# A change to a kernel

A Trainium2 kernel in raw Bass. Each change is traced through the code before it is run; then its result is given, and at the end why.

## The inputs

From the reference program:

~~~python
D_MODEL = 1024
BATCH = 1
SEQ = 1024
DEPTH = 1
DEC_BATCH = 8
DEC_SEQ = 1
PAST_LEN = 8192
PAGE_SIZE = 128
D_MIX = 2 * D_MODEL
D_SSD = D_MIX // 2
SSD_HEAD_DIM = 64
SSD_HEADS = D_SSD // SSD_HEAD_DIM
SSD_STATE = 128
SSD_GROUPS = 2
CONV_K = 4
SSD_CONV_DIM = D_SSD + 2 * SSD_GROUPS * SSD_STATE
D_MLSTM = D_MIX - D_SSD
MLSTM_HEADS = 4
MLSTM_DK = D_MLSTM // MLSTM_HEADS
MLSTM_DV = D_MLSTM // MLSTM_HEADS
CHUNK = 128
PEER_HEADS = 8
PEER_NKEYS = 128
PEER_EXPERTS = PEER_NKEYS * PEER_NKEYS
PEER_DKEY = 256
PEER_TOPK = 16
PEER_BLOCK = 256
ALPHA = (2.0 * DEPTH) ** 0.25
BETA = (8.0 * DEPTH) ** -0.25
LN_EPS = 1e-5
IN_SPLITS = (D_SSD, SSD_CONV_DIM, SSD_HEADS, D_MLSTM, D_MLSTM, D_MLSTM, MLSTM_HEADS, MLSTM_HEADS)
IN_COLS = sum(IN_SPLITS)
kernel_name = 'hybrid_ssd_mlstm_peer_step'
~~~

The reference program's inputs, by name, type and shape:

~~~text
x_prompt: float32 [1, 1024, 1024]
x_sample: float32 [8, 1, 1024]
state_ssd: float32 [1, 8, 16, 64, 128]
state_ssd_conv: float32 [1, 8, 3, 1536]
state_mlstm_c: float32 [1, 8, 4, 256, 256]
state_mlstm_n: float32 [1, 8, 4, 256]
state_mlstm_m: float32 [1, 8, 4]
state_mlstm_conv: float32 [1, 8, 3, 1024]
w_in: float32 [1, 1024, 5656]
conv_ssd_w: float32 [1, 4, 1536]
conv_ssd_b: float32 [1, 1536]
dt_bias: float32 [1, 16]
a_log: float32 [1, 16]
d_skip: float32 [1, 16]
ssd_norm_g: float32 [1, 1024]
conv_m_w: float32 [1, 4, 1024]
conv_m_b: float32 [1, 1024]
w_mq: float32 [1, 4, 256, 256]
w_mk: float32 [1, 4, 256, 256]
b_igate: float32 [1, 4]
b_fgate: float32 [1, 4]
mlstm_norm_g: float32 [1, 4, 256]
w_out: float32 [1, 2048, 1024]
ln1_g: float32 [1, 1024]
ln1_b: float32 [1, 1024]
peer_wq: float32 [1, 1024, 2048]
peer_keys: float32 [1, 8, 2, 128, 128]
peer_u: float32 [1, 16384, 1024]
peer_v: float32 [1, 16384, 1024]
ln2_g: float32 [1, 1024]
ln2_b: float32 [1, 1024]
~~~

## The kernel

This version passes the check below. Parts that the changes do not touch are left out, as marked.

~~~python
import concourse.bass as bass
from concourse import mybir
from concourse.alu_op_type import AluOpType as ALU
from contextlib import ExitStack
import numpy as np
P = 128
D = 1024
KD = D // P
SEQ = 1024
CH = 128
NCH = SEQ // CH
NSMP = 8
# ... lines 13 to 19 left out
PH, NK, TOPK = 8, 128, 16
# ... lines 21 to 26 left out
ALPHA = 2.0 ** 0.25
# ... lines 28 to 31 left out
NB = 4
class Chain:
    def __init__(self, eng, sem, base=0, plain=None):
        self.eng, self.sem, self.base, self.plain, self.n = eng, sem, base, plain, 0
    def link(self, ins):
        ins.then_inc(self.sem, 1)
        self.n += 1
        self.eng.wait_ge(self.sem, self.base + self.n)
# ... lines 40 to 53 left out
def free(eng, sem, value):
    if not isinstance(value, int) or value > 0:
        eng.wait_ge(sem, value)
def build(nc, a, o):
# ... lines 58 to 70 left out
    with top:
        phase_sems = []
        def sem(name):
            phase_sems.append(nc.alloc_semaphore(name=name))
            return phase_sems[-1]
# ... lines 76 to 79 left out
        PB = top.enter_context(nc.psum_tensor("PB", [P, 8, 512], f32))
        ident = top.enter_context(nc.sbuf_tensor("ident", [P, P], f32))
        def two(b):
            return PB[:, b:b + 2, :].rearrange("p a n -> p (a n)")
        with ExitStack() as ctx:
            def sb(name, shape, dt=f32):
                return ctx.enter_context(nc.sbuf_tensor(name, shape, dt))
# ... lines 87 to 386 left out
        s_wo = [nc.alloc_semaphore(name=f"w_out{n}") for n in range(4)]
        with ExitStack() as late:
            wo = late.enter_context(nc.sbuf_tensor("wo", [P, 16, D], f32))
# ... lines 390 to 397 left out
def build_scan(nc, a, o, ctx, sem, PB, ident, two, wo, s_wo, mt0, cht_d, chs_d, tok_d, rows_d, rows_s_d, bc_d, mixt_d):
# ... lines 399 to 401 left out
    V, S, G, T = nc.vector, nc.scalar, nc.gpsimd, nc.tensor
    B = NSMP
    def sb(name, shape, dt=f32):
        return ctx.enter_context(nc.sbuf_tensor(name, shape, dt))
# ... lines 406 to 415 left out
    def wide(ap, n):
        return ap.unsqueeze(2).to_broadcast([ap.shape[0], ap.shape[1], n])
# ... lines 418 to 431 left out
    stt, mv, rs = sb("stt", [P, MH, 6]), sb("mv", [P, MH, 2]), sb("rs", [P, 5])
# ... lines 433 to 461 left out
        V.tensor_tensor_reduce(out=sq[0:r, :], in0=y, in1=y, scale=1.0 / D, scalar=EPS,
                               op0=ALU.mult, op1=ALU.add, accum_out=rs[0:r, 0:1])
# ... lines 464 to 517 left out
    with nc.Block() as block:
# ... lines 519 to 546 left out
                sp.sem_inc(s["passed"], 1)
# ... lines 548 to 597 left out
                pe.sem_inc(s["passed"], 1)
# ... lines 599 to 620 left out
                pe.sem_inc(s["passed"], 1)
# ... lines 622 to 853 left out
        def _(dve):
# ... lines 855 to 943 left out
            dve.wait_ge(s["stored"], 16 * NCH)
            V.memset(mixT[:, :, :], 0.0).then_inc(s["pad"], 1)
def build_peer(nc, a, o, L_):
    f32, f32r, u32 = mybir.dt.float32, mybir.dt.float32r, mybir.dt.uint32
    ACT = mybir.ActivationFunctionType
    X = mybir.AxisListType.X
    PB, ident, two, sem, wo, s_wo = (L_[k] for k in ("PB", "ident", "two", "sem", "wo", "s_wo"))
    mixt_d, wp_d = (L_[k] for k in ("mixt_d", "wp_d"))
    V, S, T = nc.vector, nc.scalar, nc.tensor
    GATHERED, DENSE, SAMPLE = 5, (5, 6, 7), 8
    ORDER = (0, 1, 5, 6, 2, 7, 3, 4, 8)
    PICK = {t: p for p, t in enumerate(ORDER)}
    NP = len(ORDER)
    ND = len(DENSE)
# ... lines 958 to 966 stand in the diff
    def dram(name, shape, dt=f32):
        return nc.dram_tensor(name, shape, dt).ap()
    x1_d = dram("x1all_d", (NPAD, D))
    xt_d = dram("xt_d", (ND, P, KD, CH))
    pk_d = dram("pk_d", (NCH + 1, P, 4, HK))
# ... lines 972 to 994 stand in the diff
        with ExitStack() as first:
            first.enter_context(nc.sbuf_tensor("wo_hold", [P, 16, D], f32))
            wp = first.enter_context(nc.sbuf_tensor("wp", [P, NHC, KD, NK], f32))
        with ExitStack() as second:
            def sb2(name, shape):
                return second.enter_context(nc.sbuf_tensor(name, shape, f32))
# ... lines 1001 to 1004 left out
            it = sb2("it", [P, ND, 3, HK])
            oha, ohb = sb2("oha", [P, 2, 4, P]), sb2("ohb", [P, 2, 4, P])
            sb2("v_hold", [P, 896 + 3 * D + 6 * D])
            xraw = sb2("xraw", [P, KD, TD])
        x1g_b = sb("x1gb", [P, D])[:, :]
# ... lines 1010 to 1022 left out
        x1 = sb("x1", [P, D])
        x1T = sb("x1T", [P, KD, CH])
        gb1, gb2 = sb("gb1", [P, D]), sb("gb2", [P, D])
# ... lines 1026 to 1050 stand in the diff
        ixs = sb("ixs", [P, NSMP], u32)
# ... lines 1052 to 1059 stand in the diff
            "pkl pkt pkc oh gmm gev xdl xdh xdlo ut utc utl g1 hgs ws g2 x1dl tr trc sgel gz go").split()}
        s_wp = [sem(f"w_scores{n}") for n in range(4)]
        s_mt = [sem(f"mixt{n}") for n in range(2)]
        s_u = [sem(f"u_rows{n}") for n in range(NB)]
        s_v = [sem(f"v_rows{n}") for n in range(NB)]
# ... lines 1065 to 1070 stand in the diff
        s_vb = [sem(f"v_block{n}") for n in range(8)]
        s_gb = [sem(f"gates_in{n}") for n in range(2)]
# ... lines 1073 to 1075 left out
        with nc.Block() as block:
            @block.sync
            def _(sp):
# ... lines 1079 to 1083 left out
                def load_x(p):
# ... lines 1085 to 1088 left out
                    sp.dma_start(x1[:, :], a["x_tok"][tok(ORDER[p]), :]).then_inc(s["xr"], 16)
                def wide(dst, name, done):
                    sp.dma_start(dst, a[name].partition_broadcast(P)).then_inc(done, 16)
                def load_x1g(c):
                    sp.wait_ge(s["x1st"], 16 * PICK[c])
                    sp.dma_start(x1g[c], x1_d[tok(c), :]).then_inc(s_xg[(c - 1) % 2], 16)
                def load_gix(c):
# ... lines 1096 to 1101 stand in the diff
                    elif b == 3:
                        sp.wait_ge(s["gmm"], GQ)
                    else:
                        sp.wait_ge(s["ut"], 2 * (b - 3))
                    sp.dma_start(ubd[b % 4], a["peer_u"][b * P:(b + 1) * P, :]).then_inc(s_ub[b % 4], 16)
                def load_v(b):
                    if b < 3:
                        sp.wait_ge(s["sco"], 4 * NP)
# ... lines 1110 to 1115 left out
                    sp.dma_start(vbd[b % 8], a["peer_v"][b * P:(b + 1) * P, :]).then_inc(s_vb[b % 8], 16)
# ... lines 1117 to 1129 left out
                wide(gb1[:, :], "ln1_g", s["gl1"])
                wide(gb2[:, :], "ln1_b", s["gl2"])
                load_mt(1, 0)
                for j in range(NHC):
# ... lines 1134 to 1141 stand in the diff
                for t in range(SD):
                    q, at = background(t)
                    p = q + 1
                    if at == 0 and q + 2 < NP:
# ... lines 1146 to 1206 stand in the diff
                load_g(0)
                load_g(1)
                for b in range(NBLK):
# ... lines 1210 to 1212 left out
                        load_v(b + 7)
                    if b % 8 == 1 and 8 < b < NBLK - 8:
# ... lines 1215 to 1224 stand in the diff
                        sp.wait_ge(s["mixg"], 4 * NP - 3)
                        sp.wait_ge(s["x1st"], 16 * PICK[SAMPLE])
                        for n in range(3):
# ... lines 1228 to 1234 stand in the diff
                for n in range(len(x1s), NSMP):
                    sp.wait_ge(s["dot"], U_SLOTS + n - len(x1s) + 1)
# ... lines 1237 to 1241 left out
            def _(pool):
                nc.gpsimd.iota(iou, [[1, P]], 0, 0).then_inc(s["iou"], 1)
                pool.wait_ge(s["iou"], 1)
                def gather(buf, table, index, done):
# ... lines 1246 to 1258 stand in the diff
                        pool.wait_ge(s_gix[c % 2], 16 * (c // 2 if c % 2 == 0 else (c + 1) // 2))
                    if t == U_SLOTS:
                        pool.wait_ge(s["trc"], 1)
                    if t < U_SLOTS + NSMP:
# ... lines 1263 to 1275 stand in the diff
                            pool.wait_ge(s["xdh"], 1)
                        nc.gpsimd.tensor_tensor(xds[:, 1, 2 * k:2 * k + 2, :], xraw[:, 2 * k:2 * k + 2, :],
                                                xds[:, 0, 2 * k:2 * k + 2, :].bitcast(f32), ALU.subtract).then_inc(s["xdlo"], 1)
                for b in range(NSMP):
                    if b < NB:
                        v_free(U_SLOTS - NB + b)
                    else:
                        pool.wait_ge(s["dot"], U_SLOTS + NSMP)
                    pool.sem_inc(s["passed"], 1)
                    gather((vbf if b < NB else ub)[:, b % NB, :], "peer_v", ixs[:, b:b + 1], s_vs[b])
            @block.vector
            def _(dve):
                ch = Chain(dve, c_p, 0, s["passed"])
                def norm1(p, step):
                    if step == 0:
                        dve.wait_ge(s["mixg"], 4 * p + 1)
                        dve.wait_ge(s["xr"], 16 * (p + 1))
                        V.scalar_tensor_tensor(x1[:, :], x1[:, :], ALPHA, two(2), ALU.mult, ALU.add).then_inc(s["stt"], 1)
                        dve.wait_ge(s["stt"], p + 1)
                    elif step == 1:
                        V.bn_stats(st6[:, 0, :], x1[:, 0:512])
                        ch.link_plain(V.bn_stats(st6[:, 1, :], x1[:, 512:D]))
                    elif step == 2:
                        ch.link(V.bn_aggr(mv[:, :], st6[:, :, :]))
                        V.tensor_scalar(mv[:, 1:2], mv[:, 1:2], EPS, None, ALU.add).then_inc(s["var"], 1)
                    elif step == 3:
# ... lines 1302 to 1316 stand in the diff
                    return ch.n
                def past(n):
                    dve.wait_ge(c_p, n)
                    dve.sem_inc(s["passed"], 1)
# ... lines 1321 to 1338 left out
                def pick(p, part, step):
                    nh = 4 if p else 2
                    h0 = nh * part
                    hs, ls = slice(h0, h0 + nh), slice(2 * h0, 2 * (h0 + nh))
# ... lines 1343 to 1348 left out
                    if step < nh:
                        if step % 2 == 0:
                            dve.wait_ge(s["scc"], 4 * p + (h0 + step) // 2 + 1)
# ... lines 1352 to 1354 left out
                    if step == 0:
                        ch.link(V.tensor_copy(idf[:, ls, :], idx[:, ls, :]))
                        V.tensor_copy(steps1[:, :, 0:1], idx_of[:, :, 0, 0:1])
                        V.tensor_tensor(steps1[:, :, 1:TOPK], idx_of[:, :, 0, 1:TOPK], idx_of[:, :, 0, 0:TOPK - 1], ALU.subtract)
                        for lo, i0, ni, nj in ((0, 0, 2, 16), (32, 2, 2, 8), (48, 4, 4, 4), (64, 8, 8, 2)):
                            last = V.tensor_tensor(sums[:, :, lo:lo + ni * nj].rearrange("p h (x y) -> p h x y", x=ni),
                                                   pairs_of[:, :, 0, i0:i0 + ni].unsqueeze(3).to_broadcast([P, nh, ni, nj]),
                                                   pairs_of[:, :, 1, 0:nj].unsqueeze(2).to_broadcast([P, nh, ni, nj]), ALU.add)
# ... lines 1363 to 1387 stand in the diff
                        ch.link(V.tensor_tensor(q4, q4, by.unsqueeze(2).to_broadcast([P, nh, TOPK, TOPK]), ALU.mult))
                        ch.link(V.tensor_reduce(res[:, n, hs, :].rearrange("p h k -> p (h k)"), eqh, X, ALU.add))
                    else:
# ... lines 1391 to 1404 stand in the diff
                            ch.link(last)
# ... lines 1406 to 1412 stand in the diff
                        ch.link(V.bn_aggr(mv7[:, :], st7[:, :, :]))
                        V.tensor_scalar(mv7[:, 1:2], mv7[:, 1:2], EPS, None, ALU.add).then_inc(s["yvar"], 1)
                    elif step == 5:
# ... lines 1416 to 1444 stand in the diff
                    j = b // 8
                    if b % 8 == 0:
# ... lines 1447 to 1451 left out
                def u_low(b, x):
                    dve.wait_ge(s["utc"], 2 * b + x + 1)
                    V.tensor_tensor(uts[:, b % 2, 1, 4 * x:4 * x + 4, :].rearrange("p k e -> p (k e)"), PB[:, 7, :],
                                    uts[:, b % 2, 0, 4 * x:4 * x + 4, :].rearrange("p k e -> p (k e)").bitcast(f32), ALU.subtract).then_inc(s["utl"], 1)
                dve.wait_ge(s["iou"], 1)
# ... lines 1457 to 1462 stand in the diff
                for step in range(6):
                    norm1(0, step)
                dve.wait_ge(s["x1"], 1)
                V.tensor_copy(x1g_a[:, :], x1[:, :]).then_inc(s["x1c"], 1)
                dve.wait_ge(s["x1c"], 1)
                for step in range(8):
                    pick(0, 0, step)
# ... lines 1470 to 1477 stand in the diff
                        if block_slot(b) == t:
                            u_low(b + 1, 1)
                    if t < U_SLOTS + NSMP:
                        dve.wait_ge(s_u[t % NB], 16 * (t // NB + 1))
                        if t < U_SLOTS:
                            if t % CH == 0 and c:
                                dve.wait_ge(s_xg[(c - 1) % 2], 16 * ((c + 1) // 2))
                            by, into = x1g[c], hid[:, h % 2, k:k + 1]
                        else:
                            b = t - U_SLOTS
                            dve.wait_ge(s_xs[b % len(x1s)], 16 * (b // len(x1s) + 1))
# ... lines 1489 to 1503 stand in the diff
                        n = ACC0[t]
# ... lines 1505 to 1524 stand in the diff
                    for step in range(24):
                        if 1 + step * 21 // 23 == t:
                            pick(0, 1 + step // 8, step % 8)
                    if 1 <= q < NP:
                        for step in range(22):
# ... lines 1530 to 1537 left out
                    if t == 316:
# ... lines 1539 to 1541 left out
                        dve.wait_ge(s["sco"], 4 * NP)
# ... lines 1543 to 1578 left out
                V.tensor_scalar(mv[0:r, 1:2], mv[0:r, 1:2], EPS, None, ALU.add).then_inc(s["yvar"], 1)
# ... lines 1580 to 1582 left out
                V.scalar_tensor_tensor(x1[0:r, :], x1[0:r, :], mv[0:r, 1:2], gb2[0:r, :], ALU.mult, ALU.add).then_inc(s["y"], 1)
            @block.scalar
            def _(act):
# ... lines 1586 to 1590 left out
                def root1(p):
                    act.wait_ge(s["var"], p + 1)
                    S.activation(mv[:, 1:2], mv[:, 1:2], ACT.Sqrt).then_inc(s["sq"], 1)
# ... lines 1594 to 1596 left out
                def evac_x1(p):
# ... lines 1598 to 1601 left out
                    S.copy(x1T[:, :, :].rearrange("p k t -> p (k t)"), two(6)).then_inc(s["x1tc"], 1)
                def exp(p, part):
# ... lines 1604 to 1610 stand in the diff
                        act.dma_start(o["y"][tok(r), :], acc[r]).then_inc(s["stored"], 16)
                    else:
                        act.dma_start(o["y"][tok(r), :], x1d[:, r - GATHERED, :]).then_inc(s["stored"], 16)
                def evac_gates(q):
# ... lines 1615 to 1618 left out
                    t0 = (q % 8) * 4
# ... lines 1620 to 1638 left out
                evac_scores(0, 0)
                evac_scores(0, 1)
# ... lines 1641 to 1657 stand in the diff
                    if q + 1 < NP:
                        if at == (4 if q else 11):
                            root1(q + 1)
                        if at == (12 if q else 16):
                            act.wait_ge(s["x1"], q + 2)
                            act.dma_start(x1_d[tok(ORDER[q + 1]), :], x1[:, :]).then_inc(s["x1st"], 16)
                        if at == (14 if q else 17):
                            evac_x1(q + 1)
                        if at == 16 and ORDER[q + 1] in DENSE:
                            act.wait_ge(s["x1tc"], q + 2)
                            act.dma_start(xt_d[DENSE.index(ORDER[q + 1])], x1T[:, :, :]).then_inc(s["xtst"], 16)
# ... lines 1669 to 1720 left out
            def _(pe):
# ... lines 1722 to 1734 left out
                    pe.sem_inc(s["passed"], 1)
# ... lines 1736 to 1754 left out
                    pe.sem_inc(s["passed"], 1)
# ... lines 1756 to 1770 left out
                def block_v(b):
                    if b == 0:
                        pe.wait_ge(s["ysum"], 3)
# ... lines 1774 to 1789 left out
                    mix(1, j)
                for i in range(16, 32):
# ... lines 1792 to 1808 stand in the diff
                                mix(2, j)
                        if t == 16:
# ... lines 1811 to 1826 left out
                    if t in (243, 244, 245):
                        d = t - 243
                        if d == 0:
                            pe.wait_ge(s["stt"], NP)
# ... lines 1831 to 1833 left out
                        pe.sem_inc(s["passed"], 1)
# ... lines 1835 to 1850 left out
                        pe.sem_inc(s["passed"], 1)
# ... lines 1852 to 1876 left out
def kernel(x_prompt, x_sample, state_ssd, state_ssd_conv, state_mlstm_c, state_mlstm_n, state_mlstm_m,
# ... lines 1878 to 1890 left out
    row = np.zeros((D, P), w.dtype)
# ... lines 1892 to 1946 left out
~~~

## The check

Each version is built for the chip and then run in the instruction-level simulator with its race detector on. The run must end, and the outputs must be finite and agree with the reference within bounds. A version can fail by a data race, a semaphore race, a deadlock, NaN or inf, wrong values, a read of memory that it has not written, or a refusal by the build. The simulator fills memory that was never written with NaN and refuses most reads of bytes that still belong to an earlier tile. The race detector takes semaphore waits and drains, with what follows from them, as order. Queue order serves between TensorE's matmuls and transposes, except in the row-tile case below; on another engine it does not order a compute instruction's write after an earlier compute instruction's read, whatever the distance. It also counts as data races, when nothing orders them, two engines on one PSUM bank and 32-partition quadrant, reads included; two matmuls from different row tiles of one tiling mode into one bank and quadrant; and two Pool instructions in which different Q7 cores both read or both write the same 16 partitions, the cores being counted from each operand's start partition. A wait on an engine's compute instruction covers its earlier compute instructions. Most reads of SBUF or PSUM bytes last written under another tensor's name are refused, padding included.

## Change 1, to the kernel above

~~~diff
--- before.py
+++ after.py
@@ -958,9 +958,9 @@
     TD = ND * CH
     HK = PH * TOPK
     U_SLOTS = GATHERED * CH
-    LAG = TOPK
+    LAG, LAG_PE, SD = TOPK, TOPK + 4, 320
+    PE_ROWS = SD - LAG_PE
     SLOTS = U_SLOTS + LAG
-    SD = 320
     NBLK = NE // P
     GQ = TD // 4
     NG32 = TD // 32
@@ -972,23 +972,26 @@
     gd_d = dram("gd_d", (NG32, P, NBLK * 32))
     def background(s):
         return (0, s) if s < 24 else ((s + 12) // 36, (s + 12) % 36)
-    def by_pe(v):
-        s = v + LAG
-        if s >= SD:
-            return False
-        return not (s % 16 in (3, 8, 13) and (s < 144 or 168 <= s < 272 or 296 <= s))
-    n_pe = [0]
-    for v in range(U_SLOTS):
-        n_pe.append(n_pe[-1] + by_pe(v))
-    n_ax = [v - n_pe[v] for v in range(U_SLOTS + 1)]
+    def v_rows(t):
+        if t < LAG_PE:
+            return ()
+        if t < SD:
+            return (t - LAG_PE,)
+        if t < SD + LAG_PE - LAG:
+            v = PE_ROWS + 2 * (t - SD)
+            return (v, v + 1)
+        return (t - LAG,)
+    def by_dve(v):
+        return max(0, v - PE_ROWS)
     def parts_before(p):
         return 2 * p + 2 if p else 0
     def quad_slot(q):
         return 246 + q * 72 // GQ
     def block_slot(b):
         return SD + 1 + b * 13 // 5
-    NORM2 = (144, 272, 400, 528)
-    ACC0 = {2: 0, 164: 1, 292: 2, 390: 3, 440: 4}
+    SUMS = (CH + LAG_PE, 2 * CH + LAG_PE)
+    NORM2 = (258, 278, 400, 528)
+    ACC0 = {302: 2, 390: 3, 440: 4}
     with ExitStack() as ctx:
         def sb(name, shape, dt=f32):
             return ctx.enter_context(nc.sbuf_tensor(name, shape, dt))
@@ -1026,25 +1029,25 @@
         vals = sb("vals", [P, NHC, TOPK])
         idx = sb("idx", [P, NHC, TOPK], u32)
         idf = idx[:, :, :].bitcast(f32)
-        topv = sb("topv", [P, PH, TOPK])
         pos = sb("pos", [P, PH, TOPK], u32)
-        pa = sb("pa", [P, 2, PH, TOPK], u32)
-        paf = pa[:, :, :, :].bitcast(f32)
+        pa = sb("pa", [P, PH, TOPK], u32)
+        paf = (pos[:, :, :].bitcast(f32), pa[:, :, :].bitcast(f32))
         iof = sb("iof", [P, P])
         iou = work[:, 0:P].bitcast(mybir.dt.int32)
         starts = sb("starts", [P, TOPK])
         io = iof[:, 0:TOPK]
         ones4 = sb("ones4", [P, TOPK], u32)
         res = sb("res", [P, 4, PH, TOPK])
-        res_ix = res[:, 3, :, :].bitcast(u32)
+        topv = res[:, 0, :, :]
+        res_ix = res[:, 3, :, :].rearrange("p h k -> p (h k)").bitcast(u32)
         exf = sb("exf", [P, PH, TOPK])
-        gt = sb("gt", [P, PH, TOPK])
         sg = sb("sg", [P, PH])
         st6, mv = sb("st6", [P, 2, 6]), sb("mv1", [P, 2])
         ub, vbf = sb("ub", [P, NB, D]), sb("vbf", [P, NB, D])
         gix = [sb(f"gix{n}", [P, 2, PH, TOPK]) for n in range(2)]
-        hid, wg = sb("hid", [P, 2, TOPK]), sb("wg", [P, 2, TOPK])
-        dg = sb("dg", [P, 2, P])
+        gixv = [sb(f"gixv{n}", [P, HK], u32)[:, :] for n in range(2)]
+        hid, wg, wgv = sb("hid", [P, 2, TOPK]), sb("wg", [P, 2, TOPK]), sb("wgv", [P, 2, TOPK])
+        dg, fold = sb("dg", [P, 2, 2, 64]), sb("fold", [P, 64])
         x1g_a, acc_a = sb("x1g", [P, D]), sb("acc", [P, D])
         st7, mv7 = sb("st7", [P, 2, 6]), sb("mv7", [P, 2])
         mvd = sb("mvd", [P, ND, 2])
@@ -1052,8 +1055,13 @@
         ggs, hids = sb("ggs", [P, NSMP]), sb("hids", [P, NSMP])
         acc_b = x1T[:, :, :].rearrange("p k t -> p (k t)")
         x1s = (work[:, 0:D], work[:, D:2 * D], mt[:, :, :, :].rearrange("p a j t -> p (a j t)"), x1g_a[:, :], acc_b)
-        x1g = (x1g_a[:, :], x1g_a[:, :], x1g_b, x1g_a[:, :], x1g_b)
-        acc = (acc_a[:, :], acc_a[:, :], acc_a[:, :], acc_b, acc_a[:, :])
+        x1g = (x1g_a[:, :], acc_a[:, :], x1g_b, x1g_a[:, :], x1g_b)
+        acc = (x1g_a[:, :], acc_a[:, :], acc_a[:, :], acc_b, acc_a[:, :])
+        gixu = [g[:, 1, :, :].rearrange("p h k -> p (h k)").bitcast(u32) for g in gix]
+        def gates_of(p):
+            return res[:, 2, :, :] if p else gix[0][:, 0, :, :]
+        def pair_major(row):
+            return row.rearrange("p (a h m) -> p h m a", a=2, h=PH)
         s = {n: sem("pk_" + n) for n in (
             "xr gl1 gl2 mixg stt var sq mulg x1 x1c x1st x1t x1tc xtst sco scc hf top0 exp0 pick pkst "
             "iota iou passed ix0 dot gelu gate diag pv ax acc0 ysum yvar ysq ymul y stored "
@@ -1065,6 +1073,8 @@
         s_vs = [sem(f"smp_v{n}") for n in range(NSMP)]
         s_xs = [sem(f"smp_x{n}") for n in range(len(x1s))]
         s_gix = [sem(f"picks{n}") for n in range(2)]
+        s_gixv = [sem(f"v_picks{n}") for n in range(2)]
+        s_wgv = [sem(f"v_gates{n}") for n in range(2)]
         s_xg = [sem(f"x1g{n}") for n in range(2)]
         s_gst = [sem(f"gates_out{n}") for n in range(2)]
         s_ub = [sem(f"u_block{n}") for n in range(4)]
@@ -1096,6 +1106,28 @@
                     sp.wait_ge(s["pkst"], 16 * PICK[c])
                     sp.dma_start(gix[c % 2][:, :, :, :],
                                  pk_d[c, :, 2:4, :].rearrange("p a (h k) -> p a h k", h=PH)).then_inc(s_gix[c % 2], 16)
+                def load_first_gixv(part):
+                    sp.wait_ge(s["ix0"], part + 1)
+                    free(sp, s_gixv[0], 64 * part)
+                    for e in range(2):
+                        for g in range(2):
+                            sp.dma_start(gixv[0][64 * e:64 * e + 64, 64 * g + 16 * part:64 * g + 16 * part + 16],
+                                         gixu[0][64 * g:64 * g + 64, 64 * e + 16 * part:64 * e + 16 * part + 16]).then_inc(s_gixv[0], 16)
+                def load_gixv(c):
+                    sp.wait_ge(s["pkst"], 16 * PICK[c])
+                    if c == 2:
+                        sp.wait_ge(s["pv"], CH // 2)
+                    for e in range(2):
+                        for g in range(2):
+                            sp.dma_start(gixv[c % 2][64 * e:64 * e + 64, 64 * g:64 * g + 64],
+                                         pk_d[c, 64 * g:64 * g + 64, 3, 64 * e:64 * e + 64].bitcast(u32)).then_inc(s_gixv[c % 2], 16)
+                def turn_gates(hv):
+                    sp.wait_ge(s["gate"], hv + 1)
+                    free(sp, s["diag"], 8 * (hv - 1))
+                    for e in range(2):
+                        for g in range(2):
+                            sp.dma_start(wgv[64 * e:64 * e + 64, hv % 2, 8 * g:8 * g + 8],
+                                         wg[64 * g:64 * g + 64, hv % 2, 8 * e:8 * e + 8]).then_inc(s_wgv[hv % 2], 16)
                 def load_u(b):
                     if b < 3:
                         sp.wait_ge(s["pkt"], ND)
@@ -1134,8 +1166,6 @@
                     load_wp(j)
                 load_mt(1, 1)
                 load_x(1)
-                sp.wait_ge(s["x1"], 1)
-                wide(gb2[:, :], "ln2_g", s["gl2"])
                 load_mt(1, 2)
                 load_mt(1, 3)
                 load_mt(2, 0)
@@ -1146,61 +1176,50 @@
                         load_mt(q + 2, 1)
                     if at == 6 and q + 2 < NP:
                         load_mt(q + 2, 2)
-                    if at == 8 and p < NP:
-                        sp.wait_ge(s["mulg"], p + 1)
-                        wide(gb1[:, :], "ln1_b", s["gl1"])
                     if at == 10 and q + 2 < NP:
                         load_mt(q + 2, 3)
-                    if at == 12 and p + 1 < NP:
-                        sp.wait_ge(s["x1"], p + 1)
-                        wide(gb1[:, :], "ln1_g", s["gl1"])
                     if at == 15 and p + 1 < NP:
                         load_x(p + 1)
                     if (t == 22 or at == 32) and q + 3 < NP:
                         load_mt(q + 3, 0)
+                    if t in (1, 8, 15, 23):
+                        load_first_gixv(t // 7)
                     if t == 64:
                         load_gix(1)
-                    if t == 128:
-                        sp.wait_ge(s["dot"], CH)
-                        sp.wait_ge(s["acc0"], 1)
+                        load_gixv(1)
                         load_x1g(1)
-                    if t == 152:
-                        sp.wait_ge(s["ymul"], 1)
-                        wide(gb2[:, :], "ln2_b", s["gl2"])
-                    if t == 157:
-                        sp.wait_ge(s["y"], 1)
-                        wide(gb2[:, :], "ln2_g", s["gl2"])
                     if t == 172:
                         sp.wait_ge(s["ysum"], 1)
                         load_gix(2)
+                        load_gixv(2)
                     if t == 242:
                         sp.wait_ge(s["mixg"], 4 * NP - 3)
                         for d in range(ND):
                             sp.wait_ge(s["pkst"], 16 * PICK[DENSE[d]])
                             sp.dma_start(pkd[:, d, :, :], pk_d[DENSE[d], :, 0:3, :]).then_inc(s["pkl"], 16)
                         load_x1g(2)
-                    if t == 256:
-                        sp.wait_ge(s["dot"], 2 * CH)
-                        sp.wait_ge(s["acc0"], 2)
-                        load_x1g(3)
+                    if t == 254:
+                        sp.wait_ge(s["x1"], NP)
+                        wide(gb1[:, :], "ln2_g", s["gl1"])
+                        wide(gb2[:, :], "ln2_b", s["gl2"])
                     if t == 274:
                         sp.wait_ge(s["sco"], 4 * NP)
                         for d in range(ND):
                             sp.wait_ge(s["xtst"], 16 * (d + 1))
                             sp.dma_start(xraw[:, :, d * CH:(d + 1) * CH], xt_d[d]).then_inc(s["xdl"], 16)
-                        sp.wait_ge(s["x1"], NP)
-                        wide(gb1[:, :], "ln2_g", s["gl1"])
-                    if t == 280:
-                        sp.wait_ge(s["ymul"], 2)
-                        wide(gb2[:, :], "ln2_b", s["gl2"])
                     if t == 286:
                         sp.wait_ge(s["ysum"], 2)
                         load_gix(3)
+                    if t >= TOPK and t % TOPK == 0 and t // TOPK <= (PE_ROWS + TOPK - 1) // TOPK:
+                        turn_gates(t // TOPK - 1)
                     if t == 300:
                         for b in range(3):
                             load_u(b)
                         for b in range(3):
                             load_v(b)
+                    if t == 304:
+                        sp.wait_ge(s["stored"], 16)
+                        load_x1g(3)
                 load_u(3)
                 for b in range(3, 7):
                     load_v(b)
@@ -1215,10 +1234,10 @@
                         load_g(b // 8 + 1)
                     if block_slot(b) <= 386 < block_slot(b + 1):
                         sp.wait_ge(s["dot"], 3 * CH)
-                        sp.wait_ge(s["acc0"], 3)
+                        sp.wait_ge(s["acc0"], 1)
                         load_x1g(4)
                     if block_slot(b) <= 408 < block_slot(b + 1):
-                        sp.wait_ge(s["ax"], n_ax[3 * CH])
+                        sp.wait_ge(s["ax"], by_dve(3 * CH))
                         load_gix(4)
                     if block_slot(b) <= 420 < block_slot(b + 1):
                         sp.wait_ge(s["pick"], NP - 1)
@@ -1228,7 +1247,7 @@
                             load_xs(n)
                     if block_slot(b) <= 560 < block_slot(b + 1):
                         sp.wait_ge(s["dot"], 4 * CH)
-                        sp.wait_ge(s["acc0"], 4)
+                        sp.wait_ge(s["acc0"], 3)
                         load_xs(3)
                         sp.wait_ge(s["stored"], 16 * 4)
                         load_xs(4)
@@ -1246,13 +1265,23 @@
                     pool.indirect_dma_start(out=buf, out_offset=None, in_=a[table],
                                             in_offset=bass.IndirectOffsetOnAxis(ap=index, axis=0)).then_inc(done, 16)
                 def v_free(v):
-                    if v >= 0 and by_pe(v):
-                        pool.wait_ge(s["pv"], n_pe[v + 1])
+                    if 0 <= v < PE_ROWS:
+                        pool.wait_ge(s["pv"], v // 2 + 1)
                     elif v >= 0:
-                        pool.wait_ge(s["ax"], n_ax[v + 1])
+                        pool.wait_ge(s["ax"], by_dve(v + 1))
+                def gather_v(v):
+                    n, h, k = v // CH % 2, v % CH // TOPK, v % TOPK
+                    m, e = k // 2, k % 2
+                    if v < CH and v % 32 == 0:
+                        pool.wait_ge(s_gixv[0], 64 * (v // 32 + 1))
+                    elif v % CH == 0 and v < PE_ROWS:
+                        pool.wait_ge(s_gixv[n], 64 * (1 if n else 5))
+                    v_free(v - NB)
+                    pool.sem_inc(s["passed"], 1)
+                    at = 64 * e + 8 * h + m
+                    gather(vbf[:, v % NB, :], "peer_v", (gixv if v < PE_ROWS else gixu)[n][:, at:at + 1], s_v[v % NB])
                 for t in range(SLOTS):
                     c, h, k = t // CH, t % CH // TOPK, t % TOPK
-                    v = t - LAG
                     if t < CH and t % 32 == 0:
                         pool.wait_ge(s["ix0"], t // 32 + 1)
                     if 0 < c < GATHERED and t % CH == 0:
@@ -1263,13 +1292,12 @@
                         free(pool, s["dot"], t - 3)
                     pool.sem_inc(s["passed"], 1)
                     if t < U_SLOTS:
-                        gather(ub[:, t % NB, :], "peer_u", gix[c % 2][:, 1, h, k:k + 1].bitcast(u32), s_u[t % NB])
+                        at = 64 * (k % 2) + 8 * h + k // 2
+                        gather(ub[:, t % NB, :], "peer_u", gixu[c % 2][:, at:at + 1], s_u[t % NB])
                     elif t < U_SLOTS + NSMP:
                         gather(ub[:, t % NB, :], "peer_u", ixs[:, t - U_SLOTS:t - U_SLOTS + 1], s_u[t % NB])
-                    if v >= 0:
-                        v_free(v - NB)
-                        pool.sem_inc(s["passed"], 1)
-                        gather(vbf[:, v % NB, :], "peer_v", gix[v // CH % 2][:, 1, v % CH // TOPK, k:k + 1].bitcast(u32), s_v[v % NB])
+                    for v in v_rows(t):
+                        gather_v(v)
                     if t in (290, 292, 294, 296):
                         k = (t - 290) // 2
                         if k == 0:
@@ -1302,15 +1330,12 @@
                         dve.wait_ge(s["sq"], p + 1)
                         ch.link(V.reciprocal(mv[:, 1:2], mv[:, 1:2]))
                     elif step == 4:
-                        dve.wait_ge(s["gl1"], 16 * max(1, 2 * p - 1))
+                        dve.wait_ge(s["gl1"], 16)
                         V.scalar_tensor_tensor(x1[:, :], x1[:, :], mv[:, 0:1], gb1[:, :], ALU.subtract, ALU.mult).then_inc(s["mulg"], 1)
                         dve.wait_ge(s["mulg"], p + 1)
                     else:
-                        if p == 0:
-                            dve.wait_ge(s["gl2"], 16)
-                        else:
-                            dve.wait_ge(s["gl1"], 32 * p)
-                        V.scalar_tensor_tensor(x1[:, :], x1[:, :], mv[:, 1:2], (gb1 if p else gb2)[:, :], ALU.mult, ALU.add).then_inc(s["x1"], 1)
+                        dve.wait_ge(s["gl2"], 16)
+                        V.scalar_tensor_tensor(x1[:, :], x1[:, :], mv[:, 1:2], gb2[:, :], ALU.mult, ALU.add).then_inc(s["x1"], 1)
                 def mark(ins):
                     ins.then_inc(c_p, 1)
                     ch.n += 1
@@ -1363,25 +1388,25 @@
                         past(mark(last))
                         return
                     step -= 1
+                    if (part, step) == (0, 0) and p >= 2:
+                        dve.wait_ge(s["pkst"], 16 * (p - 1))
                     if step < nh // 2:
                         past(top16([(sums[:, n, :], topv[:, h0 + n, :], pos[:, h0 + n, :]) for n in (2 * step, 2 * step + 1)]))
                         return
                     step -= nh // 2
+                    gt = gates_of(p)[:, hs, :]
                     if step == 0:
-                        V.tensor_tensor(gt[:, hs, :], topv[:, hs, :], topv[:, hs, 0:1].to_broadcast([P, nh, TOPK]), ALU.subtract).then_inc(s["top0"], 1)
-                        n = mark(V.tensor_scalar(pa[:, 1, hs, :], pos[:, hs, :], 4, None, ALU.logical_shift_right))
-                        V.tensor_copy(paf[:, 0, hs, :], pos[:, hs, :])
-                        past(n)
-                        ch.link(V.tensor_scalar(pa[:, 1, hs, :], pa[:, 1, hs, :], 1, 1, ALU.max, ALU.subtract))
-                        ch.link(V.tensor_tensor(pa[:, 1, hs, :], ones4[:, :].unsqueeze(1).to_broadcast([P, nh, TOPK]), pa[:, 1, hs, :], ALU.logical_shift_right))
-                        ch.link(V.tensor_tensor(pa[:, 1, hs, :], pos[:, hs, :], pa[:, 1, hs, :], ALU.bitwise_and))
-                        ch.link(V.tensor_copy(paf[:, 1, hs, :], pa[:, 1, hs, :]))
+                        V.tensor_tensor(gt, topv[:, hs, :], topv[:, hs, 0:1].to_broadcast([P, nh, TOPK]), ALU.subtract).then_inc(s["top0"], 1)
+                        ch.link(V.tensor_scalar(pa[:, hs, :], pos[:, hs, :], 4, None, ALU.logical_shift_right))
+                        ch.link(V.tensor_scalar(pa[:, hs, :], pa[:, hs, :], 1, 1, ALU.max, ALU.subtract))
+                        ch.link(V.tensor_tensor(pa[:, hs, :], ones4[:, :].unsqueeze(1).to_broadcast([P, nh, TOPK]), pa[:, hs, :], ALU.logical_shift_right))
+                        ch.link(V.tensor_tensor(pa[:, hs, :], pos[:, hs, :], pa[:, hs, :], ALU.bitwise_and))
+                        V.tensor_copy(paf[0][:, hs, :], pos[:, hs, :])
+                        ch.link(V.tensor_copy(paf[1][:, hs, :], pa[:, hs, :]))
                     elif step < 3:
                         n = step - 1
-                        if (part, n) == (0, 0) and p >= 2:
-                            dve.wait_ge(s["pkst"], 16 * (p - 1))
                         eqh = here.rearrange("p (g k) -> p g k", k=TOPK)
-                        ch.link(V.tensor_tensor(eqh, paf[:, n, hs, :].rearrange("p h k -> p (h k)").unsqueeze(2).to_broadcast([P, nh * TOPK, TOPK]),
+                        ch.link(V.tensor_tensor(eqh, paf[n][:, hs, :].rearrange("p h k -> p (h k)").unsqueeze(2).to_broadcast([P, nh * TOPK, TOPK]),
                                                 (io if n else starts[:, :]).unsqueeze(1).to_broadcast([P, nh * TOPK, TOPK]), ALU.is_equal if n else ALU.is_ge))
                         q4 = eqh.rearrange("p (h k) x -> p h k x", h=nh)
                         by = idx_of[:, :, 1, :] if n else steps1[:, :, :]
@@ -1391,14 +1416,13 @@
                         V.scalar_tensor_tensor(exf[:, hs, :], res[:, 0, hs, :], float(NK), res[:, 1, hs, :], ALU.mult, ALU.add).then_inc(s["hf"], 1)
                         dve.wait_ge(s["hf"], count)
                         if p == 0:
-                            V.tensor_copy(gix[0][:, 1, hs, :].bitcast(u32), exf[:, hs, :]).then_inc(s["ix0"], 1)
+                            V.tensor_copy(pair_major(gixu[0])[:, hs, :, :], exf[:, hs, :].rearrange("p h (m a) -> p h m a", a=2)).then_inc(s["ix0"], 1)
                         else:
-                            V.tensor_copy(res_ix[:, hs, :], exf[:, hs, :])
+                            V.tensor_copy(pair_major(res_ix)[:, hs, :, :], exf[:, hs, :].rearrange("p h (m a) -> p h m a", a=2))
                         dve.wait_ge(s["exp0"], count)
-                        ch.link(V.tensor_reduce(sg[:, hs], gt[:, hs, :], X, ALU.add))
+                        ch.link(V.tensor_reduce(sg[:, hs], gt, X, ALU.add))
                         ch.link(V.reciprocal(sg[:, hs], sg[:, hs]))
-                        gate_to = gix[0][:, 0, hs, :] if p == 0 else res[:, 2, hs, :]
-                        last = V.tensor_tensor(gate_to, gt[:, hs, :], sg[:, hs].unsqueeze(2).to_broadcast([P, nh, TOPK]), ALU.mult)
+                        last = V.tensor_tensor(gt, gt, sg[:, hs].unsqueeze(2).to_broadcast([P, nh, TOPK]), ALU.mult)
                         if p and part:
                             last.then_inc(s["pick"], 1)
                         else:
@@ -1406,7 +1430,7 @@
                 def norm2(r, step):
                     y = acc[r]
                     if step == 1:
-                        dve.wait_ge(s["ax"], n_ax[(r + 1) * CH])
+                        free(dve, s["ax"], by_dve((r + 1) * CH))
                         V.bn_stats(st7[:, 0, :], y[:, 0:512])
                         ch.link_plain(V.bn_stats(st7[:, 1, :], y[:, 512:D]))
                     elif step == 2:
@@ -1416,29 +1440,26 @@
                         dve.wait_ge(s["ysq"], r + 1)
                         ch.link(V.reciprocal(mv7[:, 1:2], mv7[:, 1:2]))
                     elif step == 7:
-                        if r < 2:
-                            dve.wait_ge(s["gl2"], 32 * (r + 1))
-                        elif r == 2:
-                            dve.wait_ge(s["gl1"], 32 * NP - 16)
-                        V.scalar_tensor_tensor(y, y, mv7[:, 0:1], (gb2 if r < 2 else gb1)[:, :], ALU.subtract, ALU.mult).then_inc(s["ymul"], 1)
+                        dve.wait_ge(s["gl1"], 32)
+                        V.scalar_tensor_tensor(y, y, mv7[:, 0:1], gb1[:, :], ALU.subtract, ALU.mult).then_inc(s["ymul"], 1)
                         dve.wait_ge(s["ymul"], r + 1)
                     elif step == 12:
-                        if r < 2:
-                            dve.wait_ge(s["gl2"], 32 * (r + 1) + 16)
+                        dve.wait_ge(s["gl2"], 32)
                         V.scalar_tensor_tensor(y, y, mv7[:, 1:2], gb2[:, :], ALU.mult, ALU.add).then_inc(s["y"], 1)
                 def add_sums(r):
-                    last_v = min((r + 1) * CH, SD - LAG)
-                    dve.wait_ge(s["pv"], n_pe[last_v])
-                    free(dve, s["ax"], n_ax[last_v])
-                    V.tensor_tensor(acc[r], acc[r], two(0), ALU.add).then_inc(s["ysum"], 1)
+                    dve.wait_ge(s["pv"], min((r + 1) * CH, PE_ROWS) // 2)
+                    if r < 2:
+                        V.scalar_tensor_tensor(acc[r], x1g[r], ALPHA, two(0), ALU.mult, ALU.add).then_inc(s["ysum"], 1)
+                    else:
+                        V.tensor_tensor(acc[r], acc[r], two(0), ALU.add).then_inc(s["ysum"], 1)
                     dve.wait_ge(s["ysum"], r + 1)
                 def one_hots(q):
                     d, t0 = 4 * q // CH, 4 * q % CH
                     dve.wait_ge(s["pkc"], d + 1)
                     free(dve, s["gmm"], q - 1)
                     for x in range(4):
-                        V.scalar_tensor_tensor(oha[:, q % 2, x, :], iof[:, :], it[:, d, 0, t0 + x:t0 + x + 1],
-                                               it[:, d, 2, t0 + x:t0 + x + 1].to_broadcast([P, P]), ALU.is_equal, ALU.mult)
+                        V.tensor_scalar(oha[:, q % 2, x, :], iof[:, :], it[:, d, 0, t0 + x:t0 + x + 1],
+                                        it[:, d, 2, t0 + x:t0 + x + 1], ALU.is_equal, ALU.mult)
                     V.tensor_tensor(ohb[:, q % 2, :, :], iof[:, :].unsqueeze(1).to_broadcast([P, 4, P]),
                                     it[:, d, 1, t0:t0 + 4].unsqueeze(2).to_broadcast([P, 4, P]), ALU.is_equal).then_inc(s["oh"], 1)
                 def gated(b):
@@ -1457,6 +1478,7 @@
                 V.tensor_copy(iof[:, :], iou).then_inc(s["iota"], 1)
                 dve.wait_ge(s["iota"], 1)
                 V.memset(ones4[:, :], TOPK - 1)
+                V.tensor_tensor(fold[:, :], ident[:, 0:64], ident[:, 64:128], ALU.add)
                 for n, first_of in enumerate((0, 16, 32, 40, 48, 52, 56, 60, 64, 66, 68, 70, 72, 74, 76, 78)):
                     last = V.memset(starts[:, n:n + 1], float(first_of))
                 ch.link(last)
@@ -1470,8 +1492,6 @@
                 for t in range(SLOTS):
                     c, h, k = t // CH, t % CH // TOPK, t % TOPK
                     q, at = background(t)
-                    v = t - LAG
-                    hv, kv = v // TOPK, v % TOPK
                     if t == SD:
                         u_low(0, 0)
                     for b in range(NBLK - 1):
@@ -1489,15 +1509,18 @@
                             by, into = x1s[b % len(x1s)], hids[:, b:b + 1]
                         V.tensor_tensor_reduce(out=ub[:, t % NB, :], in0=ub[:, t % NB, :], in1=by, scale=1.0, scalar=0.0,
                                                op0=ALU.mult, op1=ALU.add, accum_out=into).then_inc(s["dot"], 1)
-                    if t % TOPK == 0 and v >= 0:
+                    if t % TOPK == 0 and t >= TOPK:
+                        hv = t // TOPK - 1
                         dve.wait_ge(s["gelu"], hv + 1)
-                        free(dve, s["diag"], n_pe[max(v - TOPK, 0)])
-                        if hv % PH == 0 and v:
-                            dve.wait_ge(s_gix[v // CH % 2], 16 * ((v // CH + 1) // 2))
-                        V.tensor_tensor(wg[:, hv % 2, :], hid[:, hv % 2, :], gix[v // CH % 2][:, 0, hv % PH, :], ALU.mult).then_inc(s["gate"], 1)
+                        if 2 <= hv <= (PE_ROWS - 1) // TOPK + 2:
+                            dve.wait_ge(s_wgv[hv % 2], 64 * (hv // 2))
+                        if hv % PH == 0 and hv:
+                            dve.wait_ge(s_gix[hv // PH % 2], 16 * ((hv // PH + 1) // 2))
+                        V.tensor_tensor(wg[:, hv % 2, :].rearrange("p (a m) -> p m a", a=2), hid[:, hv % 2, :].rearrange("p (m a) -> p m a", a=2),
+                                        gix[hv // PH % 2][:, 0, hv % PH, :].rearrange("p (m a) -> p m a", a=2), ALU.mult).then_inc(s["gate"], 1)
                         dve.wait_ge(s["gate"], hv + 1)
-                    if t in (NORM2[0], NORM2[1]):
-                        add_sums(NORM2.index(t))
+                    if t in SUMS:
+                        add_sums(SUMS.index(t))
                     if t == SD:
                         add_sums(2)
                     if t in ACC0:
@@ -1505,20 +1528,21 @@
                         if n == 3:
                             dve.wait_ge(s["sco"], 4 * NP)
                             dve.wait_ge(s["xtst"], 16 * ND)
-                        if n in (1, 2, 4):
-                            dve.wait_ge(s["stored"], 16 * {1: 1, 2: 2, 4: 3}[n])
-                        if n:
-                            dve.wait_ge(s_xg[(n - 1) % 2], 16 * ((n + 1) // 2))
+                        if n in (2, 4):
+                            dve.wait_ge(s["stored"], 16 * {2: 2, 4: 3}[n])
+                        dve.wait_ge(s_xg[(n - 1) % 2], 16 * ((n + 1) // 2))
                         V.tensor_scalar(acc[n], x1g[n], ALPHA, None, ALU.mult).then_inc(s["acc0"], 1)
-                        dve.wait_ge(s["acc0"], n + 1)
+                        dve.wait_ge(s["acc0"], n - 1)
                     for b in range(NBLK):
                         if block_slot(b) + 1 == t:
                             gated(b)
-                    if v >= 0 and not by_pe(v):
-                        dve.wait_ge(s_v[v % NB], 16 * (v // NB + 1))
-                        free(dve, s["ax"], n_ax[v])
-                        y = acc[v // CH]
-                        V.scalar_tensor_tensor(y, vbf[:, v % NB, :], wg[:, hv % 2, kv:kv + 1], y, ALU.mult, ALU.add).then_inc(s["ax"], 1)
+                    for v in v_rows(t):
+                        if v >= PE_ROWS:
+                            hv, col = v // TOPK, TOPK // 2 * (v % 2) + v % TOPK // 2
+                            dve.wait_ge(s_v[v % NB], 16 * (v // NB + 1))
+                            free(dve, s["ax"], by_dve(v))
+                            y = acc[v // CH]
+                            V.scalar_tensor_tensor(y, vbf[:, v % NB, :], wg[:, hv % 2, col:col + 1], y, ALU.mult, ALU.add).then_inc(s["ax"], 1)
                     for r in range(len(NORM2)):
                         if 1 <= t - NORM2[r] <= 12:
                             norm2(r, t - NORM2[r])
@@ -1604,7 +1628,7 @@
                     nh = 4 if p else 2
                     hs = slice(nh * part, nh * part + nh)
                     act.wait_ge(s["top0"], parts_before(p) + part + 1)
-                    S.activation(gt[:, hs, :], gt[:, hs, :], ACT.Exp).then_inc(s["exp0"], 1)
+                    S.activation(gates_of(p)[:, hs, :], gates_of(p)[:, hs, :], ACT.Exp).then_inc(s["exp0"], 1)
                 def store_y(r):
                     act.wait_ge(s["y"], r + 1)
                     if r < GATHERED:
@@ -1641,17 +1665,18 @@
                 exp(0, 0)
                 for t in range(SLOTS):
                     q, at = background(t)
-                    v = t - LAG
-                    hv, kv = v // TOPK, v % TOPK
                     if q and at == 0 and q < NP:
                         evac_scores(q, 2)
                         evac_scores(q, 3)
-                    if v >= 0 and by_pe(v):
-                        n = n_pe[v]
-                        if kv == 0:
-                            act.wait_ge(s["gate"], hv + 1)
-                        free(act, s["pv"], n - 1)
-                        S.activation(dg[:, n % 2, :], ident[:, :], ACT.Copy, scale=wg[:, hv % 2, kv:kv + 1]).then_inc(s["diag"], 1)
+                    for v in v_rows(t):
+                        if v < PE_ROWS and v % 2 == 0:
+                            n, hv, m = v // 2, v // TOPK, v % TOPK // 2
+                            if m == 0:
+                                act.wait_ge(s_wgv[hv % 2], 64 * (hv // 2 + 1))
+                            free(act, s["pv"], n - 1)
+                            for g in range(2):
+                                last = S.activation(dg[:, n % 2, g, :], fold[:, :], ACT.Copy, scale=wgv[:, hv % 2, 8 * g + m:8 * g + m + 1])
+                            last.then_inc(s["diag"], 1)
                     if q >= 2 and at == 0 and q <= NP:
                         act.wait_ge(s["pick"], q - 1)
                         act.dma_start(pk_d[ORDER[q - 1]].rearrange("p a (h k) -> p a h k", h=PH), res[:, :, :, :]).then_inc(s["pkst"], 16)
@@ -1792,17 +1817,19 @@
                     score(0, i)
                 for t in range(SD):
                     q, at = background(t)
-                    v = t - LAG
-                    if v >= 0 and by_pe(v):
-                        c, n = v // CH, n_pe[v]
-                        pe.wait_ge(s["diag"], n + 1)
-                        pe.wait_ge(s_v[v % NB], 16 * (v // NB + 1))
-                        if v % CH == 0:
-                            free(pe, s["ysum"], c)
-                        for x in range(2):
-                            last = T.matmul(PB[:, x, :], dg[:, n % 2, :], vbf[:, v % NB, x * 512:(x + 1) * 512],
-                                            start=v % CH == 0, stop=n_pe[v + 1] == n_pe[min((c + 1) * CH, SD - LAG)])
-                        last.then_inc(s["pv"], 1)
+                    for v in v_rows(t):
+                        if v < PE_ROWS and v % 2:
+                            c, n, v0 = v // CH, v // 2, v - 1
+                            pe.wait_ge(s["diag"], n + 1)
+                            pe.wait_ge(s_v[v0 % NB], 16 * (v0 // NB + 1))
+                            pe.wait_ge(s_v[v % NB], 16 * (v // NB + 1))
+                            if v0 % CH == 0:
+                                free(pe, s["ysum"], c)
+                            for x in range(2):
+                                for g in range(2):
+                                    last = T.matmul(PB[64 * g:64 * g + 64, x, :], dg[:, n % 2, g, :], vbf[:, (v0 + g) % NB, x * 512:(x + 1) * 512],
+                                                    start=v0 % CH == 0, stop=v + 1 == min((c + 1) * CH, PE_ROWS), tile_position=(0, 64 * g))
+                            last.then_inc(s["pv"], 1)
                     if q == 0:
                         for j in range(16):
                             if 9 + j * 13 // 15 == t:
~~~

### Trace

1. The hunks in order.
- Constants: `LAG_PE` = 20, `PE_ROWS` = 300; `v_rows`, `by_dve`, `SUMS` = (148, 276), `NORM2` = (258, 278, 400, 528), `ACC0` = {302: 2, 390: 3, 440: 4}.
- Buffers: `topv` becomes `res[:, 0]`, `pa` halves, `gt` goes; `gixv`, `wgv`, `fold` are new; `dg` is [P,2,2,64]; `x1g[1]` is `acc_a`, `acc[0]` is `x1g_a`.
- Semaphores: `s_gixv`, `s_wgv`.
- SP: `load_first_gixv`, `load_gixv`, `turn_gates`; fewer layer-norm reloads; `load_x1g(1)` at 64, `load_x1g(3)` at 304 behind `stored`.
- Pool: `gather_v`, pair-major index columns.
- DVE: fixed norm waits, new pick layout, `add_sums`, one-hots by `tensor_scalar`, permuted gates.
- ACT: two half diagonals per pair. PE: four 64-column matmuls per pair into banks 0 and 1.

2. Does the space fit? `topv`, half of `pa` and `gt` free 3 x 512 = 1536 bytes. `gixv` takes 1024, `wgv` 128, `fold` 256, and `dg` stays 1024: 1408 added. There is no growth.

3. Is the pair arithmetic right? `gixu[tok, 64a+8h+m]` holds the index for k = 2m+a. The DMA puts `gixu[64g+i, 64e+...]` at `gixv[64e+i, 64g+...]`. Row v = 2m+e gathers column `64*e + 8*h + m`, which is token group e, with a = 0 in partitions 0..63 and a = 1 in 64..127. `wgv[64e+i, 8g+m]` is token 64g+i's gate for a = e. `fold` is 1 where p%64 equals i, so the matmul of group g sums both experts into token 64g+i. The values are right.

4. PSUM flags: does `start` in one group clear the other's bits? Outputs are partitions 0..63 and 64..127, which are disjoint quadrants, and the Trainium skill's PSUM page limits the clear to bank and written quadrants. All four use row position 0, so no row tiles conflict. The first pair starts both groups in both banks.

5. `s_gixv[0]`: four parts raise it 64 each; `free(sp, s_gixv[0], 64 * part)` serialises them. Pool waits 64, 128, 192, 256 at v = 0, 32, 64, 96, and 64*5 = 320 at v = 256. `load_gixv(2)` follows `pv` 64, hence the gathers of rows 0..127. `s_gixv[1]` gets 64 once, waited at v = 128. These agree.

6. `s_wgv`: `turn_gates` runs for t = 16..304, so hv = 0..18. ACT waits `64 * (hv // 2 + 1)` at m = 0. DVE waits at hv = 2..20: hv = 20 asks 640 of `s_wgv[0]`, which ten even turns give; hv = 19 asks 576 of `s_wgv[1]`, nine odd turns. `free(sp, s["diag"], 8 * (hv - 1))` puts the next turn of the same parity after ACT's wait on the previous one. No ambiguity.

7. The handover at 320: `v_rows(319)` = (299,), `v_rows(320)` = (300, 301), 323 gives (306, 307), 324 gives (308,). No row is missed. Slot reuse: v = 300 waits `pv` 149 for v = 296, v = 304 waits `ax` 1 for v = 300. `hv` 19 is made at t = 320 before use at 322.

8. Is writing `x1g_a` in `add_sums(0)` ordered after the dots that read it? It waits `pv` 64; that follows `diag`, `s_wgv[1]`, and `gate` 8, a DVE instruction after dot 127. The order is closed. `add_sums(1)` at 276 writes `acc_a` after the dots of chunk 1 in the same manner.

9. `topv` in `res[:, 0]`: the wait on `pkst` moved before the first `top16`, so the preceding store has finished. `res[:, 0]` is overwritten by the n = 0 reduction after several `ch.link` waits that cover the read into `gt`. For p = 8 the wait is 112, seven stores, and ACT has issued them by that `q`. Closed.

10. `gb1`, `gb2`: both reloads at 254 wait `x1` NP, after the last norm1 reads. The semaphores reach 32 each; norm2(0) step 7 is at 265. The first loads were waited for by norm1, so 32 is unambiguous.

11. Who waits on `stored`, and which increments can meet it? `store_y(r)` waits `y` r+1 and issues a DMA with `.then_inc(s["stored"], 16)`, with no wait on `stored`. DVE finishes y0 at 258+12 = 270 and y1 at 278+12 = 290. Formerly y1 could not begin until `ACC0` 164 made DVE wait `stored` 16, so store 0 had landed. The new `ACC0` has no entry 1, and `add_sums(1)` waits only `pv` and `ysum`. norm2(1) waits `ax` (freed at 0), `ysq`, `gl1`, `gl2` and `ymul`. None of these depends on the completion of store 0.

12. The new wait is SP's at t = 304: `sp.wait_ge(s["stored"], 16)` before `load_x1g(3)`. Store 0 reads `x1g_a`, store 1 reads `acc_a`. Both can be in flight on ACT's queue. The Trainium skill's page on DMA says completion is not FIFO per issuing engine and that two in-flight DMAs sharing a semaphore can fill each other's count. So 16 can be reached with increments of store 1 while store 0 still reads `x1g_a`, which `load_x1g(3)` then overwrites. Does anything on SP before 304 order this? It waits `ysum` 2 at 286 and `gate` in the turns; neither concerns store 0. ACT's slot code around the call is left out, but the printed `store_y` body has no such wait.

13. DVE's `stored` waits: the 32 at 302 counts both stores, and store 2 needs `acc0` 1 behind it, so it is exact. The 48 at 440 precedes y3 at 540. Only the 16 is ambiguous.

14. Remaining places: `acc0` counts are 1, 2, 3 for n = 2, 3, 4, matching SP's waits on 1 and 3. `by_dve(384)` = 84 matches `ax` before `load_gix(4)`. The `tensor_scalar` one-hot takes two fp32 pointer scalars, which is legal.

15. Weighing: layout, slots and space hold, and no cycle of waits appears. The one fault is the wait for 16 on `stored` with two unordered increments of 16 outstanding. The data overlap on `x1g_a` is its consequence; the semaphore ambiguity is the direct form. A semaphore race is the forecast, the left-out ACT lines being the main doubt.

Verdict before the run: it fails with a semaphore race (chance of passing: 14 in 100).

### Result

The version passed the check. It also gave the right result on a Trainium2 chip.

## Why change 1 passed

A near version failed with a semaphore race:

~~~text
SemaphoreRace: Pool (I-7113) waits for semaphore $193 v_picks0 >= 64, which can be met by SP (I-6185) (incremented it to 16), SP (I-6186) (incremented it to 32), SP (I-6187) (incremented it to 48), SP (I-6188) (incremented it to 64) and also by SP (I-6192) (incremented it to 80), SP (I-6193) (incremented it to 96), SP (I-6194) (incremented it to 112), SP (I-6195) (incremented it to 128): on hardware the wait may pass after either.
~~~

From that version to this one:

~~~diff
--- before.py
+++ after.py
@@ -1109,4 +1109,5 @@
                 def load_first_gixv(part):
                     sp.wait_ge(s["ix0"], part + 1)
+                    free(sp, s_gixv[0], 64 * part)
                     for e in range(2):
                         for g in range(2):
~~~

The near version differs only by `free(sp, s_gixv[0], 64 * part)`. Each call of `load_first_gixv` starts four DMAs that raise `s_gixv[0]` by 64 in all. Pool waits `64 * (v // 32 + 1)`, so 64 at v = 0.

Without the line, `load_first_gixv` waits only for `ix0` before it starts part 1. The message shows the result: `v_picks0 >= 64` can be met by I-6185 to I-6188 (16 to 64) and also by I-6192 to I-6195 (80 to 128). The second four are likely part 1. The DMA page supplies the rule: DMAs in flight on one semaphore can fill each other's count, and completion is not FIFO per issuing engine. Pool could then read `gixv[0]` columns that have not landed.

With the line, SP waits for 64 before part 1, 128 before part 2 and 192 before part 3, so each value has one set of increments behind it. `load_gixv(2)` adds the fifth 64 only after `sp.wait_ge(s["pv"], CH // 2)`, hence after the gathers of rows 0 to 127 and Pool's wait for 256. Pool's wait for 320 is met by that load alone.

The trace in hindsight. Step 12 went wrong. It dismissed the turns: "`gate` in the turns; neither concerns store 0". At t = 304 SP runs `turn_gates(t // TOPK - 1)` before the `if t == 304` block, since 304 // 16 = 19 meets the bound (300 + 15) // 16 = 19. That is `turn_gates(18)`, which waits `gate` 19. DVE raises `gate` to 19 at its own t = 304, after `ACC0` 302, where n = 2 makes it wait `s["stored"]` for `16 * {2: 2, 4: 3}[n]` = 32.

Both stores have therefore landed when SP reaches `sp.wait_ge(s["stored"], 16)`, and `load_x1g(3)` cannot overwrite `x1g_a` under store 0. The trace assumed that a semaphore named for gates carries no other order. It did not ask what DVE had waited for before that increment, though all these lines are printed.

Step 13's "Only the 16 is ambiguous" and the ranking in step 15 fall with it. Step 5 rightly closed the place that the near version breaks.

To carry over. When several DMAs share one semaphore, follow every wait that the waiting engine passed before, back through the signalling engine's own earlier waits, before calling a low threshold ambiguous. When a load is split into parts on one semaphore, and a wait asks for less than the total, check that each part which that wait does not count is issued after the full count of the parts it counts, or after the wait itself.
